# A change to a kernel

A Trainium2 kernel in raw Bass. Each change is traced through the code before it is run; then its result is given, and at the end why.

## The inputs

From the reference program:

~~~python
D_MODEL = 1024
BATCH = 1
SEQ = 2048
DEPTH = 1
CHUNK = 64
N_META = 16
HEAD_DIM = 64
A_HEADS = 8
A_KV_HEADS = 2
A_WINDOW = 128
A_WINDOW_CHUNKS = A_WINDOW // CHUNK
B_HEADS = 8
B_KV_RANK = 128
IDX_HEADS = 8
IDX_DIM = 64
TOPK_MAX = 256
B_Q_BLOCK = 64
D_FF = -(-8 * D_MODEL // (3 * 256)) * 256
DEEPNORM_ALPHA = (2 * DEPTH) ** 0.25
DEEPNORM_BETA = (8 * DEPTH) ** -0.25
A_Q = A_HEADS * HEAD_DIM
A_KV = A_KV_HEADS * HEAD_DIM
B_Q = B_HEADS * HEAD_DIM
IN_COLS = (A_Q, A_KV, A_KV, B_Q, B_KV_RANK, IDX_HEADS * IDX_DIM, IDX_DIM, IDX_HEADS, 2 * D_MODEL)
IN_WIDTH = sum(IN_COLS)
kernel_name = "hybrid_swa_sink_dsa_gated_deepnorm"
_drawn_inputs = setup_inputs
def setup_inputs(seed: int = 0) -> dict:
    key = jax.random.key(seed)
    ks = jax.random.split(key, 24)
    def nrm(k, shape, scale):
        return jax.random.normal(k, shape, jnp.float32) * scale
    beta = DEEPNORM_BETA
    return {
        "x": nrm(ks[0], (BATCH, SEQ, D_MODEL), 1.0),
        "meta_tokens": nrm(ks[1], (N_META, D_MODEL), 1.0),
        "ln0_g": 1.0 + nrm(ks[2], (D_MODEL,), 0.02),
        "ln0_b": nrm(ks[3], (D_MODEL,), 0.02),
        "w_in": nrm(ks[4], (DEPTH, D_MODEL, IN_WIDTH), D_MODEL ** -0.5),
        "b_gate": nrm(ks[5], (DEPTH, 2 * D_MODEL), 0.02),
        "kv_norm_g": 1.0 + nrm(ks[6], (DEPTH, B_KV_RANK), 0.02),
        "w_uk": nrm(ks[7], (DEPTH, B_HEADS, B_KV_RANK, HEAD_DIM), B_KV_RANK ** -0.5),
        "w_uv": nrm(ks[8], (DEPTH, B_HEADS, B_KV_RANK, HEAD_DIM), B_KV_RANK ** -0.5),
        "k_idx_g": 1.0 + nrm(ks[9], (DEPTH, IDX_DIM), 0.02),
        "k_idx_b": nrm(ks[10], (DEPTH, IDX_DIM), 0.02),
        "sinks": nrm(ks[11], (DEPTH, A_HEADS), 0.5),
        "w_o_a": nrm(ks[12], (DEPTH, A_Q, D_MODEL), A_Q ** -0.5 * beta),
        "w_o_b": nrm(ks[13], (DEPTH, B_Q, D_MODEL), B_Q ** -0.5 * beta),
        "w_out": nrm(ks[14], (DEPTH, D_MODEL, D_MODEL), D_MODEL ** -0.5 * beta),
        "ln1_g": 1.0 + nrm(ks[15], (DEPTH, D_MODEL), 0.02),
        "ln1_b": nrm(ks[16], (DEPTH, D_MODEL), 0.02),
        "w_ff_gate": nrm(ks[17], (DEPTH, D_MODEL, D_FF), D_MODEL ** -0.5),
        "w_ff_up": nrm(ks[18], (DEPTH, D_MODEL, D_FF), D_MODEL ** -0.5),
        "w_ff_down": nrm(ks[19], (DEPTH, D_FF, D_MODEL), D_FF ** -0.5 * beta),
        "ln2_g": 1.0 + nrm(ks[20], (DEPTH, D_MODEL), 0.02),
        "ln2_b": nrm(ks[21], (DEPTH, D_MODEL), 0.02),
    }
def setup_inputs(seed=0):
    import zlib
    import numpy as np
    out = dict(_drawn_inputs(seed))
    spreads = {}
    factors = {'meta_tokens': 8.0,
     'b_gate': 8.0,
     'kv_norm_g': 8.0,
     'k_idx_g': 5.134,
     'k_idx_b': 6.364,
     'sinks': 8.0,
     'ln1_g': 2.748,
     'ln1_b': 2.729,
     'ln2_g': 2.953,
     'ln2_b': 2.749}
    for name, (base, spread) in spreads.items():
        noise = np.random.default_rng([zlib.crc32(name.encode()), seed]).standard_normal(out[name].shape)
        drawn = base * np.exp(spread * noise) if base else spread * noise
        out[name] = __import__('jax').numpy.asarray(drawn.astype(out[name].dtype))
    for name, factor in factors.items():
        out[name] = (out[name] * factor).astype(out[name].dtype)
    return out
~~~

## The kernel

This version passes the check below. Parts that the changes do not touch are left out, as marked.

~~~python
from contextlib import ExitStack
import concourse.bass as bass
from concourse import mybir
ALU = mybir.AluOpType
ACT = mybir.ActivationFunctionType
AX = mybir.AxisListType.X
F32 = mybir.dt.float32
F32R = mybir.dt.float32r
I32 = mybir.dt.int32
BF16 = mybir.dt.bfloat16
P = 128
D = 1024
KT = D // P
SEQ = 2048
META = 16
# ... lines 16 to 22 left out
GROUP = 512
NG = SEQ // GROUP
TPG = GROUP // P
ALPHA = 2.0 ** 0.25
PAD = CHUNK
LP = L + PAD
BIG = 1e37
START = 1
# ... lines 31 to 34 left out
FIRST_CHUNKS, KEY_CHUNKS = [4, 5, 10, 15, 11, 12, 13, 14], 4
# ... lines 36 to 53 left out
CELL, NPASS, RING, LEAD, NORM_AT = 4 * GROUP, 2, 4, 3, [2, 4, 6, 8]
def f32(ap):
    return ap.bitcast(F32)
class Scope(ExitStack):
# ... lines 58 to 60 left out
    def sb(self, name, shape, dt=F32):
        return self.enter_context(self.nc.sbuf_tensor(f"{self.tag}_{name}", shape, dt))
    def ps(self, name, shape):
        return self.enter_context(self.nc.psum_tensor(f"{self.tag}_{name}", shape, F32))
    def sem(self, name):
        self.all_sems.append(self.enter_context(self.nc.semaphore(f"{self.tag}_{name}")))
        return self.all_sems[-1]
    def begin(self, sp):
        for sem in self.all_sems:
            sp.sem_inc(sem, START)
    def sems(self, name, n=2):
        return [self.sem(f"{name}{i}") for i in range(n)]
# ... lines 73 to 115 left out
UNITS, LOADS = unit_order()
# ... lines 117 to 125 left out
def project_and_select(nc, x, meta_tokens, ln0_g, ln0_b, w_in, b_gate, kv_norm_g, k_idx_g, k_idx_b, h0, proj, v_nat, h_kept, c_kept, dist_kept, late_score, w_uk, wuk_t):
    c_nat_kept, c_hi_kept, c_lo_kept = c_kept
    with Scope(nc, "pj") as s:
        h_hi, h_lo = [s.sb(f"h_hi{u}", [P, KT, GROUP], F32R) for u in range(2)], [s.sb(f"h_lo{u}", [P, KT, GROUP], F32R) for u in range(2)]
        ident = s.sb("ident", [P, P])
        raw = [s.sb(f"raw{u}", [P, KT, P]) for u in range(2)]
# ... lines 132 to 134 left out
        of_units = (s.sems("w_loaded"), s.sem("hi_ready"), s.sem("lo_ready"), s.sem("acc_ready"), s.sem("acc_copied"), s.sems("stored", 3), s.sems("h_loaded"),
                    s.sem("g_loaded"), s.sem("key_loaded"), s.sem("nat_ready"), s.sem("square_ready"), s.sem("var_ready"), s.sem("rstd_ready"),
                    s.sem("norm_ready"), s.sem("back_ready"), s.sem("key_hi"), s.sem("key_lo"), s.sem("v_stored"), s.sems("n_stored"), s.sems("c_stored"))
# ... lines 138 to 143 left out
        with Scope(nc, "ln") as a:
# ... lines 145 to 162 left out
            x_loaded, w_loaded = a.sems("x_loaded"), a.sems("w_loaded", len(FIRST_CHUNKS))
            var_ready, rstd_ready, centered, scaled, h_ready = a.sem("var_ready"), a.sem("rstd_ready"), a.sem("centered"), a.sem("scaled"), a.sem("h_ready")
            h_stored = a.sems("h_stored", 3)
            turned_ready, hi_ready, lo_ready = a.sem("turned_ready"), a.sem("hi_ready"), a.sem("lo_ready")
# ... lines 167 to 185 left out
            with nc.Block() as block:
# ... lines 187 to 269 left out
                def _(dve):
# ... lines 271 to 288 left out
                    def low_part(i):
                        n = TOKENS[i][1]
                        dve.wait_ge(hi_ready, i + 1 + START)
                        dve.tensor_tensor(split_of(h_lo, hm_lo, i), turned[i % 2][:, :, 0:n], f32(split_of(h_hi, hm_hi, i)), ALU.subtract).then_inc(lo_ready, 1)
# ... lines 293 to 329 left out
                def _(act):
# ... lines 331 to 338 left out
                    def high_part(i):
                        n, g = TOKENS[i][1], i // TPG
                        act.wait_ge(turned_ready, i + 1 + START)
                        if g in (2, 3):
                            act.wait_ge(acc_ready, NF * (g - 1) + START)
                            act.wait_ge(kept_stored[g - 2], 32 + START)
                        act.activation(split_of(h_hi, hm_hi, i), turned[i % 2][:, :, 0:n], ACT.Copy).then_inc(hi_ready, 1)
# ... lines 346 to 370 left out
        with Scope(nc, "se") as a:
            w_hi, w_lo = [first_hi, a.sb("w_hi", [P, KT, P], F32R)], [first_lo, a.sb("w_lo", [P, KT, P], F32R)]
# ... lines 373 to 438 left out
            with nc.Block() as block:
                @block.sync
                def _(sp):
# ... lines 442 to 462 left out
                    def load_qi(t):
                        sp.wait_ge(qi_lo, t + START)
                        cols = slice(t * P + PAD + META, t * P + PAD + META + P)
# ... lines 466 to 468 left out
                    def store_row(u):
                        chunk, g, k = UNITS[u]
# ... lines 471 to 491 left out
                    for n in range(FIRST_STEP, LAST_STEP + 1):
                        m = n + IDX_AHEAD
                        for u in units_in(n):
                            chunk, g, k = UNITS[u]
# ... lines 496 to 521 left out
                def _(pool):
# ... lines 523 to 527 left out
                    def low_part(k, quarters=range(4)):
                        for e in quarters:
                            if e == 0:
                                pool.wait_ge(hi_ready, k + 1 + START)
                            of = slice(2 * e, 2 * e + 2)
                            last = pool.tensor_tensor(w_lo[k % 2][:, of, :], raw[k % 2][:, of, :], f32(w_hi[k % 2][:, of, :]), ALU.subtract)
                            if e == 3:
                                last.then_inc(lo_ready, 1)
# ... lines 536 to 660 left out
                def _(pe):
# ... lines 662 to 677 left out
                    def piece(u, c):
                        chunk, g, k = UNITS[u]
# ... lines 680 to 693 left out
                    def index(m, b):
# ... lines 695 to 702 left out
                        for a in range(0, wb, 512):
                            n = min(512, wb - a)
                            cols = slice(a0 + a, a0 + a + n)
# ... lines 706 to 729 left out
                def _(act):
                    def high_part(k):
                        if k == 1:
                            act.wait_ge(first_loaded[1], 16 + START)
                        else:
                            act.wait_ge(w_loaded[k % 2], 16 * (k // 2) + START)
                            act.wait_ge(acc_ready, LAST_OF_LOAD[k - 2] + 1 + START)
                        act.activation(w_hi[k % 2][:, :, :], raw[k % 2][:, :, :], ACT.Copy).then_inc(hi_ready, 1)
                    def evacuate(u):
                        chunk, g, k = UNITS[u]
# ... lines 740 to 1025 left out
def attention(nc, proj, v_nat, wuk_t, w_uv, sinks, attn, c_kept, dist_kept, score, done_with):
    c_nat_kept, c_hi_kept, c_lo_kept = c_kept
    with Scope(nc, "at") as s:
# ... lines 1029 to 1067 left out
        id_ready, const_ready, w_loaded, c_loaded = s.sem("id_ready"), s.sem("const_ready"), s.sem("w_loaded"), s.sems("c_loaded")
# ... lines 1069 to 1134 left out
        with nc.Block() as block:
            @block.sync
            def _(sp):
# ... lines 1138 to 1140 left out
                cols = slice(PAD + META, PAD + META + P)
# ... lines 1142 to 1159 left out
                def load_qb(t):
                    sp.wait_ge(misc_ready, misc_at["absorbed", t - 1, 1] + 1 + START)
                    cols = slice(t * P + PAD + META, t * P + PAD + META + P)
                    sp.dma_start(qb[:, :, :], proj[R_QB:R_QB + 512, cols].rearrange("(j p) c -> p j c", p=P)).then_inc(qb_loaded, 16)
                def load_window(t):
                    sp.wait_ge(stats_a, t + START)
                    cols = slice(t * P + PAD + META, t * P + PAD + META + P)
# ... lines 1167 to 1342 left out
            def _(pe):
# ... lines 1344 to 1351 left out
                def logits(n, b):
# ... lines 1353 to 1361 left out
                    for a in range(0, wb, 512):
                        m = min(512, wb - a)
                        cols = slice(a0 + a, a0 + a + m)
# ... lines 1365 to 1587 left out
            def _(dve):
                def latent(n, b):
# ... lines 1590 to 1603 left out
                    if b + 1 == len(blocks(t)):
                        dve.drain()
                        dve.sem_inc(u_ready, 1)
                def low_absorbed(t, n):
                    dve.wait_ge(ql_hi_ready, 2 * t + n + 1 + START)
                    dve.tensor_tensor(of_parity(ql_lo[t % 2], n), misc[:, :].rearrange("p (j q) -> p j q", j=4),
                                      f32(of_parity(ql_hi[t % 2], n)), ALU.subtract).then_inc(misc_free, 1)
                def window(t, n):
# ... lines 1612 to 1621 left out
                    dve.tensor_tensor(u_a[:, 4 * n:4 * n + 4, :].rearrange("p (j e) c -> p e j c", e=2),
                                      big_l[i % 2][:, :].rearrange("p (e j c) -> p e j c", e=2, j=2)[:, :, :, 0:WA],
                                      dist_a[:, :].rearrange("p (a b c) -> p a b c", a=1, b=1).to_broadcast([P, 2, 2, WA]),
                                      ALU.subtract).then_inc(log_free, 1)
# ... lines 1626 to 1683 left out
                def distances(t):
# ... lines 1685 to 1687 left out
                    dve.scalar_tensor_tensor(out=d[:, w - P:w], in0=query_key[:, w - P:w], scalar=float(-P * t), in1=d[:, w - P:w],
                                             op0=ALU.subtract, op1=ALU.max, reverse0=True)
# ... lines 1690 to 1732 left out
                dve.wait_ge(w_loaded, 16 * 5 + START)
# ... lines 1734 to 1741 left out
                dve.sem_inc(const_ready, 1)
# ... lines 1743 to 1761 left out
def mix_and_ffn(nc, proj, attn, h0, h1_turned_d, h1_nat, comb, f_kept, down_comb, w_o_a, w_o_b, w_out, ln1_g, ln1_b, w_gate, w_up, w_down,
                ln2_g, ln2_b, out, outer):
    with Scope(nc, "ff") as s:
# ... lines 1765 to 1778 stand in the diff
            gates_all, turned_all = r.sb("gates", [P, 4, GROUP]), r.sb("turned", [P, 4, GROUP])
        f_q = [s.sb(f"f_q{u}", [P, FT // 2, GROUP]) for u in range(5)]
        rest = s.sb("rest", [P, 2 * len(PRODUCTS) * CELL - 5 * FT // 2 * GROUP])
        raw_all = s.sb("raw", [P, 3 * KT * 2 * P])
# ... lines 1783 to 1789 left out
        w_hi, w_lo = [[w_all[:, e, u * D:u * D + D] for u in range(2)] for e in range(2)]
        gates = [gates_all[:, 2 * u:2 * u + 2, :] for u in range(2)]
        fstage = resid_all[:, 2:4, :].rearrange("p a (b c) -> p (a b) c", c=GROUP)
        fsums = resid_all[:, 4:7, :].rearrange("p a (b c) -> p (a b) c", c=GROUP)
# ... lines 1794 to 1807 stand in the diff
        mix_ready, mix_hi_ready, mix_lo_ready = s.sem("mix_ready"), s.sem("mix_hi_ready"), s.sem("mix_lo_ready")
        pair_free = s.sems("pair_free", TPG)
        sums_ready = s.sem("sums_ready")
        var_ready, rstd_ready = s.sem("var_ready"), s.sem("rstd_ready")
        h1_ready, h1_turned, h1_stored, nat_stored = s.sem("h1_ready"), s.sem("h1_turned"), s.sem("h1_stored"), s.sem("nat_stored")
        job_loaded, job_done, job_stored = s.sems("job_loaded"), s.sem("job_done"), s.sems("job_stored")
        h_loaded, h_hi_ready, h_lo_ready = s.sems("h_loaded"), s.sem("h_hi_ready"), s.sem("h_lo_ready")
        raw_loaded, sum_ready, f_hi_ready, f_lo_ready = s.sems("raw_loaded", 3), s.sems("sum_ready"), s.sem("f_hi_ready"), s.sem("f_lo_ready")
        product_ready, snapped, corner_ready, silu_ready, feat_ready = (s.sem("product_ready"), s.sem("snapped"), s.sem("corner_ready"),
                                                                        s.sem("silu_ready"), s.sem("feat_ready"))
        feat_stored = s.sems("feat_stored", 3)
        fsum_ready, fsum_stored = s.sem("fsum_ready"), s.sems("fsum_stored", 4)
        fq_loaded, b_loaded, resid_loaded = s.sems("fq_loaded", 5), s.sems("b_loaded", RING), s.sems("resid_loaded")
# ... lines 1821 to 1832 stand in the diff
        order = []
        for g in range(NG):
# ... lines 1835 to 1849 left out
        Z, X, W = 0, 2, 4
# ... lines 1851 to 1868 left out
        def h_source(p, q, e):
            ks = slice(2 * e, 2 * e + 2)
            late = slice(4 + 2 * e, 6 + 2 * e)
            return {"A11": h1_turned_d[2 * p][:, ks, :], "A12": h1_turned_d[2 * p][:, late, :], "S2": comb[p, 3][:, ks, :], "S1": comb[p, 0][:, ks, :],
                    "S3": comb[p, 2][:, ks, :], "A22": comb[p, 1][:, ks, :], "S4": h1_turned_d[2 * p + 1][:, late, :]}[PRODUCTS[q]]
        def b_source(q, k):
            even, odd = w_down[2 * k * P:2 * k * P + P, :], w_down[2 * k * P + P:2 * k * P + 2 * P, :]
            return {"A11": even[:, 0:GROUP], "A12": odd[:, 0:GROUP], "S2": down_comb[3][:, k, :], "S1": down_comb[0][:, k, :], "S3": down_comb[2][:, k, :],
                    "S4": odd[:, GROUP:D], "A22": down_comb[1][:, k, :]}[DOWN[q]]
# ... lines 1878 to 1881 left out
        with nc.Block() as block:
            @block.sync
# ... lines 1884 to 1906 stand in the diff
                            sp.wait_ge(job_stored[u], 16 * len(range(u, many, 2)) + START)
                def load_job(i):
                    kind, p, k = JOBS[i]
# ... lines 1910 to 1916 stand in the diff
                        sp.wait_ge(h1_stored, NG * 32 * TPG + START)
                    for u in range(2):
                        if kind == "h":
                            src = h1_turned_d[2 * p + u].rearrange("p (b k) c -> p b k c", b=2)[:, :, k, :]
                        else:
                            src = w_down[2 * k * P:2 * k * P + 2 * P, u * GROUP:u * GROUP + GROUP].rearrange("(b p) c -> p b c", p=P)
                        sp.dma_start(dst[:, 2 * u:2 * u + 2, :], src).then_inc(job_loaded[i % 2], 16)
                def store_job(i):
                    kind, p, k = JOBS[i]
                    src = job_m[i % 2] if i < TPG else job_f
                    to = comb[p] if kind == "h" else down_comb
                    sp.wait_ge(job_done, i + 1 + START)
                    sp.dma_start(to[:, :, k, :].rearrange("t p c -> p t c"), src).then_inc(job_stored[i % 2], 16)
                def load_h(piece):
                    p, q, e = piece // (2 * NQ), piece // 2 % NQ, piece % 2
                    if piece >= 2:
                        sp.wait_ge(h_lo_ready, piece - 1 + START)
                    if piece == 0:
                        sp.wait_ge(nat_stored, 16 * (NG - 1) + START)
                        sp.wait_ge(h1_stored, (NG - 1) * 32 * TPG + START)
                        jobs_stored(TPG)
                    if piece == 2 * NQ:
                        jobs_stored(LATE_JOBS)
                    sp.dma_start(hstage[e], h_source(p, q, e)).then_inc(h_loaded[e], 16)
                def load_raw(j):
                    it, m = divmod(j, 2)
# ... lines 1943 to 1949 stand in the diff
                    c = it % NI * 2 * P
                    sp.dma_start(raw_f[j % 3], (w_up if m else w_gate).rearrange("(k p) c -> p k c", p=P)[:, :, c:c + 2 * P]).then_inc(raw_loaded[j % 3], 16)
# ... lines 1952 to 1968 left out
                def load_b(d):
                    p, q, k = of_step(d)
                    if d >= RING:
                        sp.wait_ge(b_lo_ready, d - RING + 1 + START)
                    else:
                        sp.wait_ge(f_lo_ready, f_step(NPASS * NI - 2, NQ - 1, 1) + 1 + START)
                    if d == 0:
                        jobs_stored(len(JOBS))
# ... lines 1977 to 2002 stand in the diff
                        if g == NG - 1 and c in (3, 6):
                            load_h(2 * c // 3 - 2)
# ... lines 2005 to 2008 left out
                for step in range(F_STEPS):
# ... lines 2010 to 2021 left out
                    if (p, i) in job_of:
                        if r == 3:
                            load_job(JOBS.index(job_of[p, i]))
                        if r == 11:
                            store_job(JOBS.index(job_of[p, i]))
# ... lines 2027 to 2036 left out
                    if it == NPASS * NI - 1:
# ... lines 2038 to 2043 left out
                        if r == 8:
                            for d in range(RING):
                                load_b(d)
                sp.wait_ge(product_ready, F_STEPS + START)
                for d in range(D_STEPS):
                    p, q, k = of_step(d)
                    n = NQ * p + q
                    if d + RING < D_STEPS:
                        load_b(d + RING)
# ... lines 2053 to 2070 left out
                    sp.wait_ge(out_stored[h], 16 * TPG * NPASS + START)
            @block.gpsimd
            def _(pool):
# ... lines 2074 to 2082 stand in the diff
                def inverse_root(stage, a):
# ... lines 2084 to 2090 stand in the diff
                    pool.drain()
                    pool.tensor_tensor(b12, b22, b12, ALU.subtract)
                    pool.drain()
                    pool.tensor_tensor(b22, b22, b11, ALU.subtract)
                    pool.drain()
                    pool.tensor_tensor(b21, b21, b22, ALU.subtract)
                    pool.drain()
                    pool.sem_inc(job_done, 1)
                def low_weight(step):
                    it, q, m = split_step(step)
                    pool.wait_ge(f_hi_ready, step + 1 + START)
                    pool.tensor_tensor(ring[:, step % RING, 1, :].rearrange("p (k c) -> p k c", c=P), f_operand(it, q, m),
                                       f32(ring[:, step % RING, 0, :]).rearrange("p (k c) -> p k c", c=P), ALU.subtract).then_inc(f_lo_ready, 1)
# ... lines 2104 to 2122 stand in the diff
                for step in range(2, LEAD):
                    low_weight(step)
                for step in range(F_STEPS):
# ... lines 2126 to 2130 left out
                    if divmod(it, NI) in job_of and r == 7:
                        combine(JOBS.index(job_of[divmod(it, NI)]))
# ... lines 2133 to 2141 left out
                        inverse_root(NG + 2 * p - 1, NORM_AT.index(k))
                for a in range(TPG):
# ... lines 2144 to 2158 stand in the diff
                        act.wait_ge(w_used[1], use1(g - 1, KT - 1) + 1 + START)
                    act.activation(att_hi[:, k, :], att[:, k, :], ACT.Copy).then_inc(att_hi_ready, 1)
                def high_mix(g, n):
                    act.wait_ge(mix_ready, KT * g + n + 1 + START)
                    act.activation(mix_hi[:, n, :], mixed[n % 2], ACT.Copy).then_inc(mix_hi_ready, 1)
                def turned_h1(g, a):
                    last = g == NG - 1
# ... lines 2166 to 2171 stand in the diff
                        end = act.activation(dst[b].rearrange("p (k c) -> p k c", c=P), bank[:, 2 * pair + b, :].rearrange("p (k c) -> p k c", c=P), ACT.Copy)
                    end.then_inc(pair_free[pair], 1)
                    act.drain()
                    for b in range(2):
                        act.dma_start(h1_turned_d[g][:, 4 * b:4 * b + 4, a * P:a * P + P], dst[b].rearrange("p (k c) -> p k c", c=P)).then_inc(h1_stored, 16)
# ... lines 2177 to 2187 left out
                def high_h(piece):
                    p, q, e = piece // (2 * NQ), piece // 2 % NQ, piece % 2
                    act.wait_ge(h_loaded[e], 16 * (piece // 2 + 1) + START)
                    if p:
                        act.wait_ge(product_ready, f_step(NI * p - 1, q, 1) + 1 + START)
                    elif q < 3:
                        act.wait_ge(att_lo_ready, KT * NG + START)
                        act.wait_ge(w_used[1], use1(NG - 1, KT - 1) + 1 + START)
                    elif q < 6:
                        act.wait_ge(w_used[1], use1(NG - 1, 2 * KT - 1) + 1 + START)
                    else:
                        act.wait_ge(mix_lo_ready, KT * NG + START)
                        act.wait_ge(h1_stored, (NG - 1) * 32 * TPG + START)
                    act.activation(hop[q][0][:, 2 * e:2 * e + 2, :], hstage[e], ACT.Copy).then_inc(h_hi_ready, 1)
                def high_weight(step):
# ... lines 2203 to 2205 left out
                        act.wait_ge(raw_loaded[j % 3], 16 * (j // 3 + 1) + START)
                    else:
# ... lines 2208 to 2213 stand in the diff
                    act.wait_ge(product_ready, step + 1 + START)
                    if it:
                        act.wait_ge(feat_ready, (4 * it - 1 if q == 0 else 4 * it if q == 2 else 4 * it + 1) + START)
                    elif q == 4:
                        act.wait_ge(feat_ready, 1 + START)
                    act.activation(snap[:, 2 * m + (q == 2), :], bank[:, Z + m, :], ACT.Copy).then_inc(snapped, 1)
                def silu(it, nth, c):
                    if c == 0:
                        if it == 1:
                            act.wait_ge(nat_stored, 16 * NG + START)
                        elif it:
                            act.wait_ge(feat_stored[c], 16 * (it - 1) + START)
                            act.wait_ge(fsum_ready, 4 * (it - 1) + START)
                    elif it:
# ... lines 2228 to 2230 left out
                    elif c == 3:
                        act.wait_ge(h1_stored, 32 * TPG * NG + START)
                    if nth == 2:
                        act.wait_ge(product_ready, f_step(it, 5, 0) + 1 + START)
                        src = bank[:, Z, :]
                    else:
                        act.wait_ge(corner_ready, 6 * it + {0: 1, 1: 3, 3: 5}[nth] + START)
                        src = snap[:, int(nth == 3), :]
                    act.activation(quadrant(it, c), src, ACT.Silu).then_inc(silu_ready, 1)
                def high_a(d):
# ... lines 2241 to 2243 left out
                    if d < RING:
                        act.wait_ge(f_lo_ready, F_STEPS + START)
                    else:
                        act.wait_ge(d_used, d - RING + 1 + START)
                    act.activation(a_ring[:, d % RING, 0, :], d_operand(n, k), ACT.Copy).then_inc(a_hi_ready, 1)
                def high_b(d):
                    act.wait_ge(b_loaded[d % RING], 16 * (d // RING + 1) + START)
                    if d < RING:
                        act.wait_ge(product_ready, F_STEPS - RING + d + 1 + START)
                    else:
                        act.wait_ge(d_used, d - RING + 1 + START)
                    act.activation(ring[:, d % RING, 0, :], b_raw[:, d % RING, :], ACT.Copy).then_inc(b_hi_ready, 1)
                def store_out(p, h, a):
                    act.wait_ge(h2_ready, TPG * (2 * p + h) + a + 1 + START)
# ... lines 2258 to 2268 stand in the diff
                        high_block(g, n + 2)
                        a = turned_behind(g, n)
# ... lines 2271 to 2277 left out
                    for c in range(KT):
                        if g + 1 < NG:
                            high_att(g + 1, c)
                        high_block(g, KT + c + 2)
# ... lines 2282 to 2291 left out
                for step in range(F_STEPS + 2):
# ... lines 2293 to 2306 left out
                    if LEAD + 1 <= step + LEAD < F_STEPS and step + LEAD >= RING:
# ... lines 2308 to 2310 left out
                    if it == 0 and r == 12:
                        store_h1(NG - 1)
                        for n, v in enumerate((ln2_g, ln2_b)):
                            act.dma_start(ln[n][:, :], v.to_broadcast([P, D])).then_inc(ln_loaded, 16)
# ... lines 2315 to 2335 left out
            def _(dve):
                def low_att(g, k):
                    dve.wait_ge(att_hi_ready, KT * g + k + 1 + START)
                    dve.tensor_tensor(att_lo[:, k, :], att[:, k, :], f32(att_hi[:, k, :]), ALU.subtract).then_inc(att_lo_ready, 1)
                def mix(g, n):
# ... lines 2341 to 2343 left out
                    dve.wait_ge(w_used[u], use1(g, n) + 1 + START)
# ... lines 2345 to 2347 left out
                    dve.sem_inc(gates_used[u], 1)
                    dve.sem_inc(pair_free[pair], 1)
# ... lines 2350 to 2362 left out
                def normalize(stage, tile, a, done):
# ... lines 2364 to 2369 left out
                    dve.scalar_tensor_tensor(out=tile[:, a, :], in0=tile[:, a, :], scalar=mean_var[:, a, 0:1], in1=ln[0][:, :],
                                             op0=ALU.subtract, op1=ALU.mult)
# ... lines 2372 to 2376 left out
                def low_h(piece):
                    q, e = piece // 2 % NQ, piece % 2
                    dve.wait_ge(h_hi_ready, piece + 1 + START)
                    dve.tensor_tensor(hop[q][1][:, 2 * e:2 * e + 2, :], hstage[e], f32(hop[q][0][:, 2 * e:2 * e + 2, :]), ALU.subtract).then_inc(h_lo_ready, 1)
                def weight_sums(it, m):
# ... lines 2382 to 2390 left out
                    dve.tensor_tensor(a21, a11, a21, ALU.subtract).then_inc(sum_ready[m], 1)
                    dve.wait_ge(f_lo_ready, f_step(it, 0, m) + 1 + START)
                    dve.drain()
                    dve.tensor_tensor(a11, s1, a11, ALU.subtract).then_inc(sum_ready[m], 1)
                    dve.drain()
                def last_sum(it, m):
                    b = raw_f[(2 * it + m) % 3]
                    dve.wait_ge(f_lo_ready, f_step(it, 1, m) + 1 + START)
                    dve.tensor_tensor(b[:, 4:8, 0:P], b[:, 4:8, 0:P], b[:, 0:4, 0:P], ALU.subtract).then_inc(sum_ready[m], 1)
# ... lines 2400 to 2415 left out
                def low_a(d):
                    p, q, k = of_step(d)
                    dve.wait_ge(a_hi_ready, d + 1 + START)
                    dve.tensor_tensor(a_ring[:, d % RING, 1, :], d_operand(NQ * p + q, k), f32(a_ring[:, d % RING, 0, :]), ALU.subtract).then_inc(a_lo_ready, 1)
                def feature_sum(it, j):
                    a11, a22, a12, a21 = [quadrant(it, c) for c in range(4)]
                    s1, s3, s2, s4 = [fsums[:, c, :] for c in range(4)]
                    out_to, x, y, op = ((s1, a21, a22, ALU.add), (s3, a11, a21, ALU.subtract), (s2, s1, a11, ALU.subtract), (s4, a12, s2, ALU.subtract))[j]
                    if it:
                        dve.wait_ge(fsum_stored[j], 16 * it + START)
                    elif j == 0:
# ... lines 2427 to 2429 left out
                def gather(p, q, a):
# ... lines 2431 to 2439 left out
                    src = bank[:, (0 if q in (0, 2, 4, 6) else TPG) + a, :]
                    dve.drain()
                    if first:
# ... lines 2443 to 2448 stand in the diff
                    mix(0, n)
                dve.wait_ge(ln_loaded, 32 + START)
# ... lines 2451 to 2462 stand in the diff
                weight_sums(0, 1)
                for piece in range(2, 6):
                    low_h(piece)
# ... lines 2466 to 2535 left out
            def _(pe):
                def weights(u, use):
                    pe.wait_ge(hi_ready[u], use + 1 + START)
                    pe.wait_ge(lo_ready[u], use + 1 + START)
                def turned(dst, u, first, count, hi, lo, hi_first, waits=None):
# ... lines 2541 to 2547 left out
                def mix(g, n):
# ... lines 2549 to 2552 left out
                    turned(bank[:, 2 * pair + 1, :], n % 2, 4, 4, att_hi, att_lo, 4, KT * g + 4 if n == 0 else None).then_inc(w_used[n % 2], 1)
                def natural(u, first, last_one, hi, lo, at, order=range(TPG), free=None):
# ... lines 2555 to 2563 left out
                    if last_one:
                        pe.drain()
                        pe.sem_inc(w_used[u], 1)
                    else:
                        last.then_inc(w_used[u], 1)
# ... lines 2569 to 2584 left out
                def product(step):
# ... lines 2586 to 2605 left out
                    dst = bank[:, {0: Z, 1: X, 2: Z, 3: W, 4: Z, 5: Z, 6: W}[q] + m, :]
# ... lines 2607 to 2645 left out
def build(nc, x, meta_tokens, ln0_g, ln0_b, w_in, b_gate, kv_norm_g, w_uk, w_uv, k_idx_g, k_idx_b, sinks, w_o_a, w_o_b,
          w_out, ln1_g, ln1_b, w_ff_gate, w_ff_up, w_ff_down, ln2_g, ln2_b, out, phases=4):
# ... lines 2648 to 2655 left out
    with Scope(nc, "out") as outer:
# ... lines 2657 to 2664 left out
        if phases > 3:
            h1_turned = nc.dram_tensor("h1_turned", (NG, P, KT, GROUP), F32, kind="Internal").ap()
# ... lines 2667 to 2688 left out
~~~

## The check

Each version is built for the chip and then run in the instruction-level simulator with its race detector on. The run must end, and the outputs must be finite and agree with the reference within bounds. A version can fail by a data race, a semaphore race, a deadlock, NaN or inf, wrong values, a read of memory that it has not written, or a refusal by the build. The simulator fills memory that was never written with NaN and refuses most reads of bytes that still belong to an earlier tile.

## Change 1, to the kernel above

~~~diff
--- before.py
+++ after.py
@@ -1765,14 +1765,15 @@
         ident = s.sb("ident", [P, P])
         ln = [s.sb(f"ln{n}", [P, D]) for n in range(2)]
         resid_all = s.sb("resid", [P, 2 * TPG, D])
-        ring = s.sb("ring", [P, RING, 2, GROUP], F32R)
         sum1 = s.sb("sum1", [P, 2, GROUP])
         snap = s.sb("snap", [P, 4, GROUP])
         spare = s.sb("spare", [P, GROUP])
         bank = s.ps("bank", [P, 8, GROUP])
         with Scope(nc, "ff_rounded") as r:
+            ring = r.sb("ring", [P, RING, 2, GROUP], F32R)
             pairs = [r.sb(f"pair{q}", [P, 2, 4, GROUP], F32R) for q in range(len(PRODUCTS))]
             a_ring = r.sb("a_ring", [P, RING, 2, GROUP], F32R)
+        w_o_first = s.sb("w_o", [P, KT // 2, D])
         with Scope(nc, "ff_mixing") as r:
             att = r.sb("att", [P, KT, GROUP])
             beneath = r.sb("beneath", [P, 10 * CELL])
@@ -1794,14 +1795,16 @@
         turned_to = [[turned_all[:, 2 * u + b, :] for b in range(2)] for u in range(2)]
         last_turned_to = [spare[:, :], fstage[:, 3, :]]
         raw = [raw_all[:, 4 * D + u * D:4 * D + u * D + D] for u in range(2)]
+        w_o_half = [w_o_first[:, :, :], raw_all[:, 0:4 * D].rearrange("p (k c) -> p k c", c=D)]
         part_a, part_b, mixed = snap[:, 0, :], snap[:, 1, :], [snap[:, 2 + u, :] for u in range(2)]
         hop = [[pairs[q][:, e, :, :] for e in range(2)] for q in range(len(PRODUCTS))]
         hstage = [resid_all[:, e, :].rearrange("p (k c) -> p k c", c=GROUP) for e in range(2)]
         job_f = resid_all[:, 0:2, :].rearrange("p a (b c) -> p (a b) c", c=GROUP)
-        job_m = [raw_all[:, 2 * u * D:2 * u * D + 2 * D].rearrange("p (a c) -> p a c", c=GROUP) for u in range(2)]
+        job_m = [turned_all[:, :, :], gates_all[:, :, :]]
         raw_f = [raw_all[:, u * 2 * D:u * 2 * D + 2 * D].rearrange("p (k c) -> p k c", c=2 * P) for u in range(3)]
         b_raw = raw_all[:, 4 * D:6 * D].rearrange("p (s c) -> p s c", c=GROUP)
         const_ready, ln_loaded = s.sem("const_ready"), s.sem("ln_loaded")
+        w_o_loaded = s.sem("w_o_loaded")
         w_loaded, hi_ready, lo_ready, w_used = s.sems("w_loaded"), s.sems("hi_ready"), s.sems("lo_ready"), s.sems("w_used")
         att_loaded, att_hi_ready, att_lo_ready, h0_loaded = s.sems("att_loaded"), s.sem("att_hi_ready"), s.sem("att_lo_ready"), s.sem("h0_loaded")
         gates_loaded, gates_used = s.sems("gates_loaded"), s.sems("gates_used")
@@ -1821,12 +1824,15 @@
         a_hi_ready, a_lo_ready, b_hi_ready, b_lo_ready = s.sem("a_hi_ready"), s.sem("a_lo_ready"), s.sem("b_hi_ready"), s.sem("b_lo_ready")
         d_used, d_sums, added = s.sem("d_used"), s.sem("d_sums"), s.sem("added")
         h2_ready, out_stored = s.sem("h2_ready"), outer.all_sems
-        LOADED1 = 4 * 32 + 4 * 16
         def use1(g, b):
             return KT * g + b // 2
-        def loaded1(g, b):
-            i = b // 2
-            return LOADED1 * g + (32 * (i + 1) if i < 4 else 128 + 16 * (i - 3))
+        def loaded1(g, c):
+            return 16 * (KT // 2 * g + c // 2 + 1)
+        def block_parts(b):
+            dst = slice(0, KT // 2), slice(KT // 2, KT)
+            return [(d, h[:, :, b * P:b * P + P]) for d, h in zip(dst, w_o_half)]
+        def as_k(t):
+            return t.rearrange("p (k c) -> p k c", c=P)
         def turned_behind(g, n):
             a = n - 1
             return a if g and 0 <= a < TPG else None
@@ -1884,23 +1890,25 @@
             def _(sp):
                 s.begin(sp)
                 outer.begin(sp)
-                cols = lambda w, c: w.rearrange("(k p) c -> p k c", p=P)[:, :, c * P:c * P + P]
-                as_k = lambda t: t.rearrange("p (k c) -> p k c", c=P)
-                def chunk(u, use, parts):
-                    sp.wait_ge(lo_ready[u], use + START)
-                    for dst, src in parts:
-                        sp.dma_start(dst, src).then_inc(w_loaded[u], 16)
-                def load_w_o(g, n):
-                    u = n % 2
-                    chunk(u, use1(g, n), [(as_k(raw[u])[:, 0:4, :], cols(w_o_a, n)), (as_k(raw[u])[:, 4:8, :], cols(w_o_b, n))])
+                def load_w_o(quarter):
+                    c = slice(2 * quarter * P, 2 * quarter * P + 2 * P)
+                    for dst, src in zip(w_o_half, (w_o_a, w_o_b)):
+                        sp.dma_start(dst[:, :, c], src.rearrange("(k p) c -> p k c", p=P)[:, :, c]).then_inc(w_o_loaded, 16)
                 def load_gates(g, n):
                     u = n % 2
                     sp.wait_ge(gates_used[u], 4 * g + n // 2 + START)
+                    if g == NG - 1:
+                        sp.wait_ge(job_stored[1], 16 + START)
                     for b in range(2):
                         row = n * P + R_GATE + b * D
                         sp.dma_start(gates[u][:, b, :], proj[row:row + P, g * GROUP + PAD + META:(g + 1) * GROUP + PAD + META]).then_inc(gates_loaded[u], 16)
                 def load_w_out(g, c):
-                    chunk(c % 2, use1(g, KT + c), [(raw[c % 2], w_out[c * P:c * P + P, :])])
+                    u = c % 2
+                    if c >= 2:
+                        sp.wait_ge(lo_ready[u], use1(g, KT + c) + START)
+                    elif g:
+                        sp.wait_ge(lo_ready[u], use1(g - 1, 2 * KT - 2 + c) + 1 + START)
+                    sp.dma_start(raw[u], w_out[c * P:c * P + P, :]).then_inc(w_loaded[u], 16)
                 def jobs_stored(many):
                     for u in range(2):
                         if many > u:
@@ -1910,7 +1918,12 @@
                     dst = job_m[i % 2] if i < TPG else job_f
                     if i < TPG:
                         jobs_stored(i - 1)
-                        sp.wait_ge(h1_stored, 2 * 32 * TPG + START)
+                        if i % 2:
+                            for u in range(2):
+                                sp.wait_ge(gates_used[u], 4 * (3 + i // 2) + START)
+                            sp.wait_ge(h1_stored, 2 * 32 * TPG + START)
+                        else:
+                            sp.wait_ge(h1_stored, (2 + i // 2) * 32 * TPG + START)
                     else:
                         jobs_stored(i)
                         sp.wait_ge(h_lo_ready, 2 * NQ * (2 if i >= LATE_JOBS else 1) + START)
@@ -1943,7 +1956,8 @@
                     if j >= 3:
                         sp.wait_ge(f_lo_ready, f_step((j - 3) // 2, NQ - 1, (j - 3) % 2) + 1 + START)
                     elif j < 2:
-                        jobs_stored(TPG)
+                        for u in range(2):
+                            sp.wait_ge(lo_ready[u], use1(NG - 1, KT - 2 + u) + 1 + START)
                     else:
                         for u in range(2):
                             sp.wait_ge(lo_ready[u], KT * NG + START)
@@ -1977,26 +1991,28 @@
                     sp.dma_start(b_raw[:, d % RING, :], b_source(q, k)).then_inc(b_loaded[d % RING], 16)
                 def load_resid(p, h):
                     sp.dma_start(resid[h].rearrange("p a d -> p (a d)"), h1_nat[2 * p + h]).then_inc(resid_loaded[h], 16)
-                load_w_o(0, 0)
-                load_w_o(0, 1)
+                load_w_o(0)
                 load_gates(0, 0)
                 load_gates(0, 1)
+                load_w_o(1)
                 for n, v in enumerate((ln1_g, ln1_b)):
                     sp.dma_start(ln[n][:, :], v.to_broadcast([P, D])).then_inc(ln_loaded, 16)
+                load_w_o(2)
+                load_w_o(3)
                 for g in range(NG):
                     for n in range(2 if g == 0 else 0, KT):
-                        if g == NG - 1 and n == 4:
-                            store_job(TPG - 1)
-                        load_w_o(g, n)
                         if n % 2:
                             load_gates(g, n - 1)
                             load_gates(g, n)
+                        if n in (2, 4):
+                            load_w_out(g, n // 2 - 1)
                     for c in range(KT):
-                        load_w_out(g, c)
-                        if g == 2 and c % 2:
-                            load_job(c // 2)
-                            if c >= 3:
-                                store_job(c // 2 - 1)
+                        if c >= 2:
+                            load_w_out(g, c)
+                        if g >= 2 and c in (0, 1):
+                            load_job(2 * g - 4 + c)
+                        if g >= 2 and c in (4, 5):
+                            store_job(2 * g - 8 + c)
                         if g == NG - 1 and c == 1:
                             load_raw(0)
                             load_raw(1)
@@ -2074,9 +2090,15 @@
                 pool.memset(half[:, :], -0.5)
                 make_identity(nc, pool, ident, const_ready)
                 pool.drain()
-                def low_part(u, use):
-                    pool.wait_ge(hi_ready[u], use + 1 + START)
-                    pool.tensor_tensor(w_lo[u], raw[u], f32(w_hi[u]), ALU.subtract).then_inc(lo_ready[u], 1)
+                def low_part(g, b):
+                    u = b % 2
+                    pool.wait_ge(hi_ready[u], use1(g, b) + 1 + START)
+                    if b < KT:
+                        for d, src in block_parts(b):
+                            last = pool.tensor_tensor(as_k(w_lo[u])[:, d, :], src, as_k(f32(w_hi[u]))[:, d, :], ALU.subtract)
+                        last.then_inc(lo_ready[u], 1)
+                    else:
+                        pool.tensor_tensor(w_lo[u], raw[u], f32(w_hi[u]), ALU.subtract).then_inc(lo_ready[u], 1)
                 def low_mix(g, n):
                     pool.wait_ge(mix_hi_ready, KT * g + n + 1 + START)
                     pool.tensor_tensor(mix_lo[:, n, :], mixed[n % 2], f32(mix_hi[:, n, :]), ALU.subtract).then_inc(mix_lo_ready, 1)
@@ -2084,7 +2106,7 @@
                     pool.wait_ge(var_ready, TPG * stage + a + 1 + START)
                     pool.tensor_tensor(rstd[:, a:a + 1], var_eps[:, a:a + 1], half[:, :], ALU.pow).then_inc(rstd_ready, 1)
                 def combine(i):
-                    t = job_m[i % 2] if i < TPG else job_f
+                    t = job_f
                     b11, b21, b12, b22 = [t[:, c, :] for c in range(4)]
                     pool.wait_ge(job_loaded[i % 2], 32 * (i // 2 + 1) + START)
                     pool.tensor_tensor(b11, b12, b11, ALU.subtract)
@@ -2104,19 +2126,19 @@
                 def low_b(d):
                     pool.wait_ge(b_hi_ready, d + 1 + START)
                     pool.tensor_tensor(ring[:, d % RING, 1, :], b_raw[:, d % RING, :], f32(ring[:, d % RING, 0, :]), ALU.subtract).then_inc(b_lo_ready, 1)
-                low_part(0, use1(0, 0))
-                low_part(1, use1(0, 1))
+                low_part(0, 0)
+                low_part(0, 1)
                 for g in range(NG):
                     for n in range(KT):
                         if g and n < TPG:
                             inverse_root(g - 1, n)
-                        low_part(n % 2, use1(g, n + 2))
+                        low_part(g, n + 2)
                         low_mix(g, n)
                     for c in range(KT):
-                        if KT + c + 2 < 2 * KT or g + 1 < NG:
-                            low_part(c % 2, use1(g, KT + c + 2))
-                        if g == 2 and c % 2:
-                            combine(c // 2)
+                        if c + 2 < KT:
+                            low_part(g, KT + c + 2)
+                        elif g + 1 < NG:
+                            low_part(g + 1, c + 2 - KT)
                         if g == NG - 1 and c == 4:
                             low_weight(0)
                             low_weight(1)
@@ -2144,15 +2166,23 @@
                     inverse_root(NG + 2 * NPASS - 1, a)
             @block.scalar
             def _(act):
-                def high_part(u, use, loaded):
-                    act.wait_ge(w_loaded[u], loaded + START)
-                    act.wait_ge(w_used[u], use + START)
-                    act.activation(w_hi[u], raw[u], ACT.Copy).then_inc(hi_ready[u], 1)
                 def high_block(g, b):
-                    if b < 2 * KT:
-                        high_part(b % 2, use1(g, b), loaded1(g, b))
-                    elif g + 1 < NG:
-                        high_part(b % 2, use1(g + 1, b - 2 * KT), loaded1(g + 1, b - 2 * KT))
+                    if b >= 2 * KT:
+                        g, b = g + 1, b - 2 * KT
+                    if g == NG:
+                        return
+                    u = b % 2
+                    if b < KT:
+                        if g == 0:
+                            act.wait_ge(w_o_loaded, 32 * (b // 2 + 1) + START)
+                        act.wait_ge(w_used[u], use1(g, b) + START)
+                        for d, src in block_parts(b):
+                            last = act.activation(as_k(w_hi[u])[:, d, :], src, ACT.Copy)
+                        last.then_inc(hi_ready[u], 1)
+                    else:
+                        act.wait_ge(w_loaded[u], loaded1(g, b - KT) + START)
+                        act.wait_ge(w_used[u], use1(g, b) + START)
+                        act.activation(w_hi[u], raw[u], ACT.Copy).then_inc(hi_ready[u], 1)
                 def high_att(g, k):
                     act.wait_ge(att_loaded[k // 4], 16 * (g + 1) + START)
                     if g:
@@ -2166,6 +2196,8 @@
                     dst = last_turned_to if last else turned_to[a % 2]
                     if g or a:
                         act.wait_ge(h1_stored, 32 * (TPG * g + a) + START)
+                    if g == 2 and a == 0:
+                        act.wait_ge(job_stored[0], 16 + START)
                     pair = pair_at["turn", g, a][0]
                     for b in range(2):
                         act.wait_ge(h1_turned, 2 * TPG * g + 2 * a + b + 1 + START)
@@ -2208,6 +2240,9 @@
                         act.wait_ge(sum_ready[m], 4 * it + {"S1": 1, "S3": 2, "S2": 3, "S4": 4}[PRODUCTS[q]] + START)
                     if step >= RING:
                         act.wait_ge(product_ready, step - RING + 1 + START)
+                    else:
+                        for u in range(2):
+                            act.wait_ge(lo_ready[u], use1(NG - 1, KT - 2 + u) + 1 + START)
                     act.activation(ring[:, step % RING, 0, :].rearrange("p (k c) -> p k c", c=P), f_operand(it, q, m), ACT.Copy).then_inc(f_hi_ready, 1)
                 def snapshot(step):
                     it, q, m = split_step(step)
@@ -2258,11 +2293,11 @@
                     row = (2 * p + h) * GROUP + a * P
                     act.dma_start(out[0, row:row + P, :], resid[h][:, a, :]).then_inc(out_stored[h], 16)
                 load_att(0)
-                high_part(0, use1(0, 0), loaded1(0, 0))
+                high_block(0, 0)
                 for k in range(KT):
                     high_att(0, k)
                     if k == 1:
-                        high_part(1, use1(0, 1), loaded1(0, 1))
+                        high_block(0, 1)
                 load_h0(0)
                 for g in range(NG):
                     for n in range(KT):
@@ -2443,6 +2478,18 @@
                         dve.scalar_tensor_tensor(out=part, in0=part, scalar=ALPHA, in1=src, op0=ALU.mult, op1=ALU.add).then_inc(added, 1)
                     else:
                         dve.tensor_tensor(part, src, part, ALU.add).then_inc(added, 1)
+                def combine(i):
+                    b11, b21, b12, b22 = [job_m[i % 2][:, c, :] for c in range(4)]
+                    dve.wait_ge(job_loaded[i % 2], 32 * (i // 2 + 1) + START)
+                    dve.tensor_tensor(b11, b12, b11, ALU.subtract)
+                    dve.drain()
+                    dve.tensor_tensor(b12, b22, b12, ALU.subtract)
+                    dve.drain()
+                    dve.tensor_tensor(b22, b22, b11, ALU.subtract)
+                    dve.drain()
+                    dve.tensor_tensor(b21, b21, b22, ALU.subtract)
+                    dve.drain()
+                    dve.sem_inc(job_done, 1)
                 for k in range(KT):
                     low_att(0, k)
                 for n in range(KT):
@@ -2451,12 +2498,16 @@
                 for g in range(NG - 1):
                     for k in range(KT):
                         low_att(g + 1, k)
+                        if g == 2 and k in (2, 4):
+                            combine(k // 2 - 1)
                     add1(g)
                     for a in range(TPG):
                         normalize(g, resid[g % 2], a, h1_ready)
                         mix(g + 1, a)
                     for n in range(TPG, KT):
                         mix(g + 1, n)
+                combine(2)
+                combine(3)
                 low_h(0)
                 low_h(1)
                 weight_sums(0, 0)
~~~

### Trace

1. The hunks in order.
- Allocation: `ring` moves into `ff_rounded`. `w_o_first` [P,4,1024] is allocated after that scope closes.
- Views: `w_o_half` is `w_o_first` plus `raw_all[:, 0:4*D]`. `job_m` moves to `turned_all` and `gates_all`. `w_o_loaded` is new.
- Counts: `loaded1` now counts w_out only. `block_parts` and `as_k` are added.
- SP helpers: `load_w_o(quarter)`, a `job_stored[1]` wait in `load_gates`, new waits in `load_w_out`, `load_job` and `load_raw`.
- SP main order: w_o is loaded once, w_out loads move, and jobs 0..3 are reordered.
- Pool: `low_part(g, b)` is new, and `combine` keeps only `job_f`.
- ACT: `high_block` is rewritten, with added waits in `turned_h1` and `high_weight`.
- DVE: it gains `combine` for jobs 0..3.

2. Space and overlay. `ring` is 4*2*512*4 = 16384 bytes per partition, and `w_o_first` is 4*1024*4 = 16384. If closing `ff_rounded` releases its bytes in stack order, `w_o_first` covers exactly `ring`, and `att` starts over `pair0` as before. The total does not grow. Does anything write `ring` while w_o is still read? The last w_o block is g=3, b=7, and b=6 and b=7 both have use 24+3 = 27. The new wait in `high_weight` is `lo_ready[u] >= use1(NG - 1, KT - 2 + u) + 1`, which is 28 for both parities. Pool's last w_o reads have then completed, and ACT's reads came before them through `hi_ready`. The overlay closes on that wait.

3. `raw_f[0]` and `raw_f[1]` cover 0:4D, the w_o_b half. `load_raw(0)` and `load_raw(1)` wait for the same 28. `raw_f[2]` covers 4D:6D, the w_out buffers, and waits for `KT * NG` = 32 per parity. Each buffer has a wait beyond its last reader.

4. w_out counts. Each parity gets four 16-increments per group. `loaded1(0,0)` = 16, `loaded1(2,5)` = 16*(8+2+1) = 176, and `loaded1(3,7)` = 256. Reuse at c=2, g=0 waits `lo_ready[0] >= use1(0,10)` = 5, meaning uses 0..4, which includes b=8. At g=1, c=0 the wait is `use1(0,14)+1` = 8. Each next DMA on a parity follows the previous landing and its readers, so these waits are unambiguous.

5. w_o loading. SP issues `load_w_o(0)`, gates, `load_w_o(1)`, ln, `load_w_o(2)` and `load_w_o(3)`. All eight DMAs add 16 to the one `w_o_loaded`, and no wait orders a quarter's completion before the next issue. The first `load_gates` calls wait only for START. ACT at b=0 waits for 32, at b=2 for 64, at b=4 for 96. Can another quarter supply part of the 32? The Trainium skill's DMA page says two DMAs in flight sharing one semaphore can satisfy an intermediate count before the first has fully landed, and that completion is not FIFO per issuing engine. Only 128 is a full count here. This is a real ambiguity; whether it produces bad data or a report depends on overlap and on how completions are tracked.

6. Jobs 0 and 1 in `job_m`. At g=2, c=0 SP runs `load_job(0)`, which waits `h1_stored` = 2*32*4 = 256, so groups 0 and 1 have left `turned_all`. At c=1 `load_job(1)` waits `gates_used` >= 12 on both parities, so gates of groups 0..2 are consumed. DVE combines job 0 after `low_att(3,2)` and job 1 after `low_att(3,4)`. SP stores them at c=4 and c=5 (`2*g-8+c` = 0, 1). ACT reaches `high_att(3,4)` after high blocks through b=13. That block's load, `load_w_out(2,5)`, precedes `store_job(1)` in SP's c=5 trip. No cycle appears at g=2.

7. Reuse after jobs 0 and 1. `turned_h1` at g=2, a=0 waits `job_stored[0] >= 16`, protecting job 0. `load_gates` at g=3 waits `job_stored[1] >= 16`, protecting job 1. Both stores are already issued by then.

8. Jobs 2 and 3. At g=3, c=0 SP runs `load_job(2)`: `jobs_stored(1)` asks `job_stored[0] >= 16`, and `h1_stored >= 384` covers group 2. At c=1 `load_job(3)` asks both parities for 16 and `gates_used >= 16`. DVE finishes `mix(3, n)` before `combine(2)` and `combine(3)`, so these can proceed. `last_turned_to` uses other bytes.

9. When are jobs 2 and 3 stored? `if g >= 2 and c in (4, 5)` gives `store_job(2)` at g=3, c=4 and `store_job(3)` at c=5. The unchanged line following the job code in the same c loop is `if g == NG - 1 and c in (3, 6): load_h(2 * c // 3 - 2)`. At c=3 the argument is 2*3//3-2 = 0.
`load_h(0)` takes the `piece == 0` branch and executes `jobs_stored(TPG)`. With many=4, u=0 waits for `16 * len(range(0, 4, 2))` = 32 above START, and u=1 also waits for 32.

10. Values at that wait: `job_stored[0]` has received 16 from job 0, and `job_stored[1]` has received 16 from job 1. Their second increments come only from `store_job(2)` and `store_job(3)`, later on the same SP stream. `combine(2)` and `combine(3)` can complete on DVE, but they increment `job_done`, not `job_stored`. No other printed code issues those stores. The old order stored job 2 at g=2, c=7 and job 3 at g=3, n=4, both before c=3; those calls were removed. SP therefore stops permanently at g=3, c=3. ACT then lacks `h_loaded[0]` for `high_h(0)` and stops too.

11. Remaining places. `job_done` is incremented by DVE for jobs 0..3 and Pool for later ones. Job 4's load requires the earlier stores, so those sources are ordered. DVE's `combine` drains between dependent operations, and its fp32 SBUF operands are legal. Pool's split `low_part` and ACT's split `high_block` increment on the last instruction; Q7 cores share partitions consistently, and ACT and Pool complete their own queues in order.

12. Weighing: the hang at `load_h(0)` is certain on every schedule, because SP waits for increments from DMAs that only SP itself would issue later. The shared `w_o_loaded` is met earlier in time, but its harm depends on completion overlap or detector treatment. The forecast is a deadlock, with a semaphore race as the main alternative.

Verdict before the run: it deadlocks (chance of passing: 2 in 100).

### Result

The version failed with a semaphore race.

~~~text
SemaphoreRace: Activation (I-26517) waits for semaphore $236 ff_w_o_loaded >= 33, which can be met by SP (I-23999) (incremented it to 17), SP (I-24000) (incremented it to 33) and also by SP (I-24013) (incremented it to 113), SP (I-24014) (incremented it to 129): on hardware the wait may pass after either.
~~~

## Trying a fix

Step 5 found this: wait 33 is 32 + START at b=0, increments 17 and 33 are `load_w_o(0)`, and 113 and 129 are `load_w_o(3)`. Each quarter needs its own semaphore. Steps 9 and 10's stop at `load_h(0)` is mended too, by storing jobs 2 and 3 before it.

~~~diff
--- before.py
+++ after.py
@@ -1805,5 +1805,5 @@
         b_raw = raw_all[:, 4 * D:6 * D].rearrange("p (s c) -> p s c", c=GROUP)
         const_ready, ln_loaded = s.sem("const_ready"), s.sem("ln_loaded")
-        w_o_loaded = s.sem("w_o_loaded")
+        w_o_loaded = s.sems("w_o_loaded", 4)
         w_loaded, hi_ready, lo_ready, w_used = s.sems("w_loaded"), s.sems("hi_ready"), s.sems("lo_ready"), s.sems("w_used")
         att_loaded, att_hi_ready, att_lo_ready, h0_loaded = s.sems("att_loaded"), s.sem("att_hi_ready"), s.sem("att_lo_ready"), s.sem("h0_loaded")
@@ -1894,5 +1894,5 @@
                     c = slice(2 * quarter * P, 2 * quarter * P + 2 * P)
                     for dst, src in zip(w_o_half, (w_o_a, w_o_b)):
-                        sp.dma_start(dst[:, :, c], src.rearrange("(k p) c -> p k c", p=P)[:, :, c]).then_inc(w_o_loaded, 16)
+                        sp.dma_start(dst[:, :, c], src.rearrange("(k p) c -> p k c", p=P)[:, :, c]).then_inc(w_o_loaded[quarter], 16)
                 def load_gates(g, n):
                     u = n % 2
@@ -2012,6 +2012,9 @@
                         if g >= 2 and c in (0, 1):
                             load_job(2 * g - 4 + c)
-                        if g >= 2 and c in (4, 5):
-                            store_job(2 * g - 8 + c)
+                        if g == 2 and c in (4, 5):
+                            store_job(c - 4)
+                        if g == NG - 1 and c == 3:
+                            store_job(2)
+                            store_job(3)
                         if g == NG - 1 and c == 1:
                             load_raw(0)
@@ -2175,5 +2178,5 @@
                     if b < KT:
                         if g == 0:
-                            act.wait_ge(w_o_loaded, 32 * (b // 2 + 1) + START)
+                            act.wait_ge(w_o_loaded[b // 2], 32 + START)
                         act.wait_ge(w_used[u], use1(g, b) + START)
                         for d, src in block_parts(b):
~~~

Each of the four semaphores receives only its quarter's two DMAs, so 32 is its full count. Jobs 2 and 3 are loaded by c=1, and `combine` needs no w_out block from c=4 on, so their stores at c=3 can finish before `load_h(0)` asks for them. Three more semaphores should fit. The main risk is an order in left-out lines or another fault hidden so far; passing is likelier than not. Chance of passing: 77 in 100.

The patched version passed the check.

The pass confirms the semaphores by quarter together with the earlier stores; it was not run on a chip. The hang was not seen in a run, so its hunk is not proven alone. The patch cures the fault and keeps the quarters in flight together. It gives up loading w_out c=4 before jobs 2 and 3 are combined. "Jobs 2 and 3 are loaded by c=1" means that their loads are issued by then. Waiting for all 128 would also do.

## Why change 1 failed

The deciding rule is in the Trainium skill's DMA page: DMAs in flight that share a semaphore can fill an intermediate count before the first has landed. The page reports stale reads from this on trn2, so a chip is exposed as well: ACT could round w_o columns that had not arrived. How often was not measured.

Before the change, w_o came through `chunk`, with `w_loaded[u]` per buffer and `sp.wait_ge(lo_ready[u], use + START)` before reuse.

The trace in hindsight. Step 5 reached the cause, with the right counts and the right page, but left open whether it "produces bad data or a report". Step 12 then ranked it behind the hang because "its harm depends on completion overlap or detector treatment". That assumed a race needs an unlucky overlap to be reported. The race detector judges whether an increment that the wait did not count is ordered after the wait or after the increments that it counted, and nothing printed orders the later quarters after either. The wait also stands at ACT's first weight block, long before SP reaches g=3, c=3, so the run stopped there.

The hang in steps 9 and 10 was never reached in a run. The printed code supports it, since `load_h(0)` asks for both stores on each `job_stored` semaphore before SP issues the later ones. The patched version issues `store_job(2)` and `store_job(3)` ahead of that wait, so its pass neither shows nor refutes the hang.

To carry over. When a change lets several DMAs be in flight on one semaphore, treat every wait below their full total as a race in itself unless each increment that it does not count is ordered after that wait, or after the landing of the DMAs that it counts. Rank it by where that wait stands in the program, ahead of a hang that lies further on.
